# A change to a kernel

A Trainium2 kernel in raw Bass. Each change is traced through the code before it is run; then its result is given, and at the end why.

## The inputs

From the reference program:

~~~python
D_MODEL = 2048
BATCH = 1
SEQ = 512
DEPTH = 2
DEC_BATCH = 1
DEC_SEQ = 32
PAST_LEN = 512
CHUNK = 64
Q_BLOCK = 128
N_ATT_LAYERS = (DEPTH + 1) // 2
N_POOL_LAYERS = DEPTH // 2
H_A = 8
DQK = 64
DV_A = 2 * DQK
W_A = H_A * DV_A
H_B = 8
Q_LORA = 512
KV_LORA = 512
NOPE_DIM = 128
ROPE_DIM = 64
V_DIM = 128
W_B = H_B * V_DIM
ROPE_THETA = 10000.0
W_ATT = W_A + W_B
ATT_SPLITS = [W_A, 2 * W_A, 3 * W_A, 3 * W_A + Q_LORA, 3 * W_A + Q_LORA + KV_LORA,
              3 * W_A + Q_LORA + KV_LORA + ROPE_DIM]
IN_ATT = 3 * W_A + Q_LORA + KV_LORA + ROPE_DIM + W_ATT
POOL_WINDOWS = (2, 4, 8, 16)
N_POOL_GROUPS = 4
W_C = D_MODEL
POOL_GW = W_C // N_POOL_GROUPS
POOL_STATE = max(POOL_WINDOWS) - 1
EPS = 1e-6
SUBLN_EPS = 1e-5
NEG_INF = -1e30
DIFF_SCALE = DQK ** -0.5
MLA_SCALE = (NOPE_DIM + ROPE_DIM) ** -0.5
kernel_name = "chunk_causal_diffattn_mla_pool_stream_step"
~~~

The reference program's inputs, by name, type and shape:

~~~text
x_prompt: float32 [1, 512, 2048]
x_sample: float32 [1, 32, 2048]
c_prompt: float32 [1, 2048]
c_sample: float32 [1, 2048]
cache_diff_k: float32 [1, 1, 512, 8, 128]
cache_diff_v: float32 [1, 1, 512, 8, 128]
cache_mla_ckv: float32 [1, 1, 512, 512]
cache_mla_kpe: float32 [1, 1, 512, 64]
state_pool: float32 [1, 1, 15, 2048]
g_norm: float32 [2, 2048]
w_ada: float32 [2, 2048, 6144]
b_ada: float32 [2, 6144]
w_in_att: float32 [1, 2048, 6208]
w_out_att: float32 [1, 2048, 2048]
lam_q1: float32 [1, 64]
lam_k1: float32 [1, 64]
lam_q2: float32 [1, 64]
lam_k2: float32 [1, 64]
g_subln: float32 [1, 128]
g_qa: float32 [1, 512]
w_uq: float32 [1, 512, 8, 128]
w_uqr: float32 [1, 512, 8, 64]
w_uk: float32 [1, 512, 8, 128]
w_uv: float32 [1, 512, 8, 128]
g_kva: float32 [1, 512]
w_in_pool: float32 [1, 2048, 4096]
w_grp_pool: float32 [1, 4, 512, 512]
scale_pool: float32 [1, 2048]
w_out_pool: float32 [1, 2048, 2048]
g_final: float32 [2048]
~~~

## The kernel

This version passes the check below. Parts that the changes do not touch are left out, as marked.

~~~python
from contextlib import ExitStack
import math
import numpy as np
import concourse.bass as bass
from concourse import mybir
F32 = mybir.dt.float32
F32R = mybir.dt.float32r
ALU = mybir.AluOpType
ACT = mybir.ActivationFunctionType
AX = mybir.AxisListType
P = 128
D = 2048
KT = D // P
NP, NS = 512, 32
R = NP + NS
HALF = R // 2
PAST = 512
HEADS = 8
QT = NP // P
KTS = PAST // P + 1
SKEYS = PAST + NS
LORA = 512
LT = LORA // P
ZT = 32
ZQ, ZK, ZV = 8, 16, 24
GT = 16
ADA_PE = 16
ADA_P0 = 16
ADA_P1 = 48
ADA_T = 96
DQK = 64
LAM_INIT = 0.8 - 0.6 * math.exp(-0.3 * 0)
EPS, SUB_EPS = 1e-6, 1e-5
DIFF_SCALE = DQK ** -0.5
MLA_SCALE = (128 + 64) ** -0.5
MASKED = -float(2 ** 100)
WIN = (2, 4, 8, 16)
PAD = 15
PIN_BYTES = 4 * (3 * (2 * PAD + R) + R + 16)
G_KPE = ADA_PE
G_Z = G_KPE + 1
G_GATE = G_Z + ZT
G_OUT = G_GATE + GT
G_O2 = G_OUT + KT
G_PIN = G_O2 + KT
G_GRP = G_PIN + 2 * KT
G_POUT = G_GRP + 4
G_END = G_POUT + KT
CHUNKS = ADA_PE // 4
LAG = 2
DLAG = 3
NORM_AT = 8
RING = 6
def turn_of(g):
    return g // 2 - (G_KPE // 2 - 1)
class Tally:
    def __init__(self, sem):
        self.sem, self.base, self.k, self.t, self.per = sem, 0, 0, None, 0
    def loop(self, t, per):
        self.base, self.k, self.t, self.per = self.base + self.k, 0, t, per
    def end(self, count):
        assert self.k == self.per, (self.k, self.per)
        self.base, self.k, self.t, self.per = self.base + self.per * count, 0, None, 0
    def inc(self, ins):
        ins.then_inc(self.sem, 1)
        self.k += 1
        return self.base + self.k + (self.per * self.t if self.t is not None else 0)
def program(nc, xT, cT, cB, w_ada_pe, w_ada_dve, bada, gnorm, w_kpe, w_z, w_gate, w_out, w_pin, w_grp, w_pout,
# ... lines 69 to 71 left out
    x1_scr = nc.dram_tensor("x_half_scratch", (KT, P, R), F32, kind="Internal").ap()
    g_scr = nc.dram_tensor("gate_scratch", (GT, P, R), F32, kind="Internal").ap()
    d_scr = nc.dram_tensor("pool_d_scratch", (KT, P, R), F32, kind="Internal").ap()
    pg_scr = nc.dram_tensor("pool_gate_scratch", (KT, P, R), F32, kind="Internal").ap()
    keep = ExitStack()
    with keep:
        def sb(name, shape, dt=F32, scope=keep):
            return scope.enter_context(nc.sbuf_tensor(name, shape, dt))
        def sem(name):
            return keep.enter_context(nc.semaphore(name))
# ... lines 82 to 141 left out
        PS = keep.enter_context(nc.psum_tensor("banks", [P, 8, 512], F32))
# ... lines 143 to 158 left out
        cond_b = sb("cond_b", [P, 2, D], scope=ada_stack)
# ... lines 160 to 266 left out
        condb_in = sem("condb_in")
# ... lines 268 to 273 left out
        mm_done = sem("mm_done")
# ... lines 275 to 321 left out
        def vchain(dve, ins):
            dve.wait_ge(dve_step, dv.inc(ins))
        def pairs(ap):
            return ap.rearrange("(t s) p n -> s t p n", s=2)
        def tile_of(pair, s, t):
            return pair[s, bass.ds(t, 1)].rearrange("t p n -> p (t n)")
        def at(ap, k):
            return ap[:, bass.ds(k, 1), :].rearrange("p k r -> p (k r)")
        def unit(u):
            return (0, u) if u < QT else (1, 2 * QT - 1 - u)
        def lower_h0(eng, k):
            eng.wait_ge(hf_ready, k + 1)
            for c, r in GROUP_ROWS:
                ins = eng.scalar_tensor_tensor(out=h_lo[:, k, r], in0=x[:, k, r], scalar=mod[:, c, k:k + 1],
                                               in1=h_hi[:, k, r].bitcast(F32), op0=ALU.add, op1=ALU.subtract)
            ins.then_inc(h_ready, 1)
        GROUP_ROWS = ((0, slice(0, NP)), (1, slice(NP, R)))
        ML_UNITS = 8 * (HEADS // 2)
        ITEMS = 9
        I_Q, I_ROPE, I_K, I_SWAP, I_V, I_QL = 0, 2, 3, 5, 6, 8
        items_at = {0: (0,), 1: (1,), 2: (2,), 3: (3,), 4: (4,), 5: (5,), 6: (6,), 7: (7, 8)}
        def item_bank(t, k):
            pair = 2 if t else (2, 4, 6, 2, 2, 4, 6, 6, 2)[k]
            return pair + (k - I_K if k in (I_K, I_K + 1) else k - I_V if k in (I_V, I_V + 1) else 0)
        FIRST_EV = (0, 0, 0, 1, 1, 3, 3, 3, 4)
        D_UNITS = 9 * (HEADS // 2)
        def d_unit(w):
            t, k = divmod(w, 9)
            return (2 * t, None) if k == 8 else (2 * t + unit(k)[0], unit(k)[1])
        def d_last(h):
            return 9 * (h // 2) + 4 * (h % 2) + 3
        def v_step(h):
            return 9 * (h // 2) + 5 * (h % 2)
# ... lines 355 to 364 left out
        def job_bank(kind, n):
            return 4 + d_jobs.index((kind, n)) % 2
        def tev_count(kind, n):
            return sum(1 for k, _ in d_jobs[:d_jobs.index((kind, n)) + 1] if k in "vt")
        def half_slots(g):
            s, half = g % 2, slice(0, D // 2)
            if g < G_O2:
                return w_hi[:, 0, s * (D // 2):(s + 1) * (D // 2)], w_hi[:, 1, s * (D // 2):(s + 1) * (D // 2)]
            return w_hi[:, s, s * (D // 2):(s + 1) * (D // 2)], w_lo[:, s, half]
        chunk_of = ((0, 1, 2), (3, 4, 5), (6, 7))
        IN_STEPS = 13
# ... lines 376 to 378 left out
        wz2, wg2, wo2, wp2, wy2 = (pairs(a) for a in (w_z, w_gate, w_out, w_pin, w_pout))
        wd2, z2, g2 = pairs(w_ada_dve), pairs(z_out), pairs(g_scr)
        CONSTS = 16 * 16
        block = keep.enter_context(nc.Block())
        @block.sync
        def _(sp):
            sp.dma_start(cond_t[:], cT).then_inc(cond_in, 16)
            def load_w(src, slot, ready=None):
                if ready is not None:
                    sp.wait_ge(split_ready, ready)
                sp.dma_start(w_raw[:, slot], src).then_inc(raw_in[slot], 16)
            def load_ada(pair_slot, src, used=None):
                if used is not None:
                    sp.wait_ge(adr_used, used)
                sp.dma_start(w_adr[:, pair_slot], src).then_inc(adr_in[pair_slot], 16)
            for g in range(ADA_PE):
                if g >= RING:
                    sp.wait_ge(mm_done, g - RING + 1)
                sp.dma_start(ring[g % RING], w_ada_pe[g]).then_inc(ring_in[g % RING], 16)
                if g == 0:
                    sp.dma_start(cond_b[:], cB.to_broadcast((P, 2 * D)).rearrange("p (a d) -> p a d", a=2)).then_inc(condb_in, 16)
                if g < ADA_P0:
                    load_ada(g % 2, w_ada_dve[g], g - 1 if g >= 2 else None)
                if g == 1:
                    sp.dma_start(x[:], xT).then_inc(x_in, 16)
            sp.wait_ge(mm_done, G_KPE - 1)
            load_w(w_kpe, G_KPE % 2)
            for a in range(ADA_P0, ADA_P0 + 2):
                load_ada(a % 2, w_ada_dve[a], a - 1)
            sp.wait_ge(mm_done, G_KPE)
            with sp.Fori(0, ZT // 2) as t:
                for s in range(2):
                    load_w(tile_of(wz2, s, t), (G_Z + s) % 2, 2 * t + G_Z - G_KPE + s)
            sp.wait_ge(h_ready, KT + 2)
            for s in range(2):
                sp.wait_ge(stored[s], 16 * 2 * LT // 2)
# ... lines 415 to 420 left out
            def load_sg(t):
                sp.dma_start(sg[:], g_scr[HEADS + 2 * t:HEADS + 2 * t + 2].rearrange("h p r -> p h r")).then_inc(sg_in, 16)
            for t in range(HEADS // 2):
# ... lines 424 to 445 left out
                if t == 0:
                    sp.wait_ge(mm_done, G_OUT)
                    for s in range(2):
                        sp.wait_ge(stored[s], 16 * (ZT + GT) // 2)
# ... lines 450 to 464 left out
            def load_head(h):
                s = h % 2
                sp.dma_start(vd[:, s], z_out[ZV + h, :, 0:NP]).then_inc(vd_in[s], 16)
                sp.dma_start(qd[:, s], z_out[ZQ + h, :, 0:NP]).then_inc(qk_in[s], 16)
                sp.dma_start(kd[:, s], z_out[ZK + h, :, 0:NP]).then_inc(qk_in[s], 16)
            vc2 = vc.rearrange("(j p) (h e) -> h p j e", p=P, e=P)
            def load_cache(t):
                sp.dma_start(kcs[:], kc[2 * t:2 * t + 2].rearrange("h p k -> p h k")).then_inc(kc_in, 16)
            def load_vcache(t):
                for s in range(2):
                    sp.dma_start(vcs[:, s], vc2[2 * t + s]).then_inc(vc_in, 16)
# ... lines 476 to 479 left out
            def load_half(src, g):
                sp.wait_ge(split_ready, g - G_KPE)
                sp.dma_start(w_raw[:, g % 2, 0:D // 2], src).then_inc(raw_in[g % 2], 16)
            def load_x_half(n):
                if n >= 2:
                    sp.wait_ge(x1_out[n % 2], 16 * (n // 2))
                sp.dma_start(x_half[n % 2][:], xT[:, n]).then_inc(x1_in[n % 2], 16)
# ... lines 487 to 516 left out
            sp.wait_ge(dfs_od, HEADS // 2)
            sp.dma_start(cond_b[:], cB.to_broadcast((P, 2 * D)).rearrange("p (a d) -> p a d", a=2)).then_inc(condb_in, 16)
            for s in range(2):
                load_half(w_out[s][:, 0:D // 2], G_O2 + s)
            for s in range(2):
                sp.wait_ge(x1_out[s], 16 * 6)
            sp.dma_start(x[:, 0:12], x1_scr[0:12].rearrange("t p r -> p t r")).then_inc(x_in, 16)
            for s in range(2):
                sp.wait_ge(x1_out[s], 16 * KT // 2)
            sp.wait_ge(df_scaled, HEADS)
            sp.dma_start(x[:, 12:KT], x1_scr[12:KT].rearrange("t p r -> p t r")).then_inc(x_rest_in, 16)
            with sp.Fori(0, KT // 2 - 1) as t:
                for s in range(2):
                    sp.wait_ge(split_ready, 2 * t + 2 + G_O2 - G_KPE + s)
                    sp.dma_start(w_raw[:, (G_O2 + s) % 2, 0:D // 2],
                                 tile_of(wo2, s, t + 1)[:, 0:D // 2]).then_inc(raw_in[(G_O2 + s) % 2], 16)
            with sp.Fori(0, KT // 2) as t:
                for s in range(2):
                    load_w(tile_of(wp2, s, t), (G_PIN + s) % 2, 2 * t + G_PIN - G_KPE + s)
                for s in range(2):
                    sp.wait_ge(adr_used, 2 * t + (ADA_P0 + ADA_P1 + s))
                    sp.dma_start(w_adr[:, 1], tile_of(wd2, s, t + (ADA_P0 + ADA_P1) // 2)).then_inc(adr_in[s], 16)
            with sp.Fori(KT // 2, KT) as t:
                for s in range(2):
                    load_w(tile_of(wp2, s, t), (G_PIN + s) % 2, 2 * t + G_PIN - G_KPE + s)
            sp.wait_ge(adr_used, ADA_P0 + ADA_P1 + KT)
            for g in range(2):
                load_w(w_grp[g], (G_GRP + g) % 2, G_GRP - G_KPE + g)
            for g in range(4):
                sp.wait_ge(d_stored, 16 * (4 * g + 4))
                if g:
                    sp.wait_ge(d_split, 4 * g)
                sp.dma_start(d_raw[:], d_scr[4 * g:4 * g + 4].rearrange("t p r -> p t r")).then_inc(grp_in, 16)
                load_w(w_grp[g + 2] if g < 2 else w_pout[g - 2], (G_GRP + g) % 2, G_GRP + 2 - G_KPE + g)
                sp.wait_ge(pg_stored, 16 * (4 * g + 4))
                for n in range(4):
                    if g:
                        sp.wait_ge(grp_y, 4 * (g - 1) + n + 1)
                    sp.dma_start(pg[:, n], pg_scr[4 * g + n]).then_inc(pg_in[n], 16)
            with sp.Fori(1, KT // 2) as t:
                for s in range(2):
                    load_w(tile_of(wy2, s, t), (G_POUT + s) % 2, 2 * t + G_POUT - G_KPE + s)
# ... lines 559 to 592 left out
            def add_squares(n):
                pool.wait_ge(ssq_zero, n)
                with pool.Fori(0, KT // 2) as t:
                    for s in range(2):
                        pool.wait_ge(sq_ready, 2 * t + (KT * n + s + 1))
                        pool.tensor_tensor(ssq[:], ssq[:], stage[:, s], ALU.add).then_inc(sq_added, 1)
                        pool.wait_ge(sq_added, 2 * t + (KT * n + s + 1))
# ... lines 600 to 608 left out
        def _(pe):
            def small(out, lhsT, rhs, start, stop):
                return pe.matmul(out, lhsT, rhs, start=start, stop=stop)
            def row_sums(n):
                if n == 0:
                    pe.wait_ge(ones_ready, 1)
                pe.wait_ge(sq_added, KT * (n + 1))
                for a in range(2):
                    m = small(PS[:, (6 if n else 2) + a, 0:HALF], ones[:], ssq[:, a * HALF:(a + 1) * HALF], True, True)
                m.then_inc(var_ready, 1)
            pe.wait_ge(cond_ready, 1)
            def ada_turn(c):
                if c == 0:
                    pe.wait_ge(consts_in, CONSTS)
                pe.wait_ge(ada_row, c + 1)
                if c:
                    pe.wait_ge(mod_ready, c)
                for q in range(4):
                    f = 2 * (4 * c + q)
                    m = pe.transpose(PS[:, 1, f:f + 2], stage[0:2, 1, q * P:(q + 1) * P], id_t[0:2, 0:2])
                m.then_inc(ada_turned, 1)
            for g in range(ADA_PE):
# ... lines 631 to 634 left out
                for k in range(4):
                    m = small(PS[0:2, 0, :], cond_t[:, 4 * (g % 4) + k, :], ring[g % RING][:, k * 512:(k + 1) * 512],
                              g % 4 == 0 and k == 0, g % 4 == 3 and k == 3)
                m.then_inc(mm_done, 1)
                if g % 4 == 1 and c:
                    ada_turn(c - 1)
                if g == ADA_PE - 7:
                    row_sums(0)
            def tile_products(slot, k, first, last):
                ks = slice(k * P, (k + 1) * P)
                for i, (w, h) in enumerate(((w_hi, h_hi), (w_hi, h_lo), (w_lo, h_hi))):
                    for a in range(2):
                        m = small(PS[:, 2 * slot + a, 0:HALF], w[:, slot, ks], h[:, k, a * HALF:(a + 1) * HALF],
                                  first and i == 0, last and i == 2)
                return m
            def big_tile(slot, h_wait=None):
                for k in range(KT):
                    if h_wait is not None:
                        pe.wait_ge(h_ready, h_wait + k + 3)
                    m = tile_products(slot, k, k == 0, k == KT - 1)
                m.then_inc(mm_done, 1)
            def big_wait(g, twice_t=0, t=0):
                pe.wait_ge(split_ready, twice_t + (g - G_KPE + 2))
                pe.wait_ge(acc_free[g % 2], t + turn_of(g))
            def big_loop(g0, first, end):
                with pe.Fori(first, end) as t:
                    for s in range(2):
                        big_wait(g0 + s, 2 * t, t)
                        big_tile((g0 + s) % 2)
            ada_turn(CHUNKS - 1)
            big_wait(G_KPE)
            big_tile(G_KPE % 2, 0)
            big_loop(G_Z, 0, ZT // 2)
            big_loop(G_GATE, 0, GT // 2 - 1)
            big_wait(G_GATE + GT - 2)
            big_tile((G_GATE + GT - 2) % 2)
            pe.wait_ge(lat_step, 2 * (2 * LT - 1))
            pe.wait_ge(adr_used, ADA_P0 + ADA_P1)
            for a in range(2):
                for hf in range(2):
                    m = small(PS[:, 4 + 2 * a + hf, 0:HALF], ones[:], lat_sum[:, a, hf * HALF:(hf + 1) * HALF], True, True)
                m.then_inc(mq_sum, 1)
            big_wait(G_GATE + GT - 1)
            big_tile((G_GATE + GT - 1) % 2)
            pe.wait_ge(acc_free[1], turn_of(G_OUT + (G_OUT + 1) % 2))
            pe.wait_ge(mq_var, 2)
# ... lines 681 to 746 left out
            def turn(w):
                i = unit(w % 8)[1]
                pe.wait_ge(ml_norm, w + 1)
                if w == 0:
                    pe.wait_ge(ml_ev, ITEMS)
                if w >= 2:
                    pe.wait_ge(ml_pt, w - 1)
                for j in range(i + 1):
                    m = pe.transpose(PS[:, 4 + w % 2, j * P:(j + 1) * P], px[:, w % 3, j * P:(j + 1) * P], id_t[:])
                m.then_inc(ml_tr, 1)
            def weighted(dst, v_hi, v_lo, p_hi, p_lo):
                for j in range(QT):
                    for n, (v, p) in enumerate(((v_hi, p_hi), (v_lo, p_hi), (v_hi, p_lo))):
                        m = small(dst[:, P * j:NP], v(j), p[:, j, P * j:NP], j == 0 and n == 0, j == QT - 1 and n == 2)
                return m
            def values(h):
                t, s = divmod(h, 2)
                es = slice(s * P, (s + 1) * P)
                pe.wait_ge(ml_pt, 4 * h + 4)
                pe.wait_ge(ml_ev, ITEMS * t + I_V + 2)
                if h >= 2:
                    pe.wait_ge(ml_fo, h - 1)
                weighted(PS[:, 6 + s, :], lambda j: vb_his[t % 2][:, j, es], lambda j: vb_los[t % 2][:, j, es],
                         pt_hi[:, s], pt_lo[:, s]).then_inc(ml_pv, 1)
# ... lines 771 to 792 left out
            SPLIT = HALF
# ... lines 794 to 860 left out
            def bank_wait(kind, n):
                j = d_jobs.index((kind, n))
                if j >= 2:
                    before = d_jobs[j - 2]
                    if before[0] == "o":
                        pe.wait_ge(df_od, before[1] + 1)
                    elif before[0] == "s":
                        pe.wait_ge(dfs_od, before[1] + 1)
                    else:
                        pe.wait_ge(df_tev, tev_count(*before))
            def d_values_in(h):
                bank = job_bank("v", h)
                pe.wait_ge(vd_in[h % 2], 16 * (h // 2 + 1))
                bank_wait("v", h)
                for b in range(QT):
                    m = pe.transpose(PS[:, bank, b * P:(b + 1) * P], vd[:, h % 2, b * P:(b + 1) * P], id_t[:])
                m.then_inc(df_vt, 1)
# ... lines 878 to 891 left out
            def d_values(h):
                s = h % 2
                pe.wait_ge(df_tev, tev_count("t", d_last(h)))
                bank_wait("o", h)
                weighted(PS[:, job_bank("o", h), :], lambda j: vr_hi[:, s, j, :], lambda j: vr_lo[:, s, j, :],
                         ptd_hi[:, s], ptd_lo[:, s]).then_inc(df_pv, 1)
            def d_sample_values(t):
                pe.wait_ge(df_tev, tev_count("t", 9 * t + 8))
                pe.wait_ge(vc_in, 32 * t + 32)
                bank = job_bank("s", t)
                bank_wait("s", t)
                for s in range(2):
                    for j in range(KTS):
                        last = j == KTS - 1
                        m = small(PS[:, bank, NS * s:NS * s + NS], vrs[0:NS, 2 * t + s, :] if last else vcs[:, s, j, :],
                                  ptds[0:NS, j, s, :] if last else ptds[:, j, s, :], j == 0, last)
                m.then_inc(dfs_pv, 1)
            def half_products(bank, g, k, h, first, last):
                ks = slice(k * P, (k + 1) * P)
                hi, lo = half_slots(g)
                for i, (w, rows_of) in enumerate(((hi, h_hi), (hi, h_lo), (lo, h_hi))):
                    for a in range(2):
                        m = small(PS[:, bank + a, 0:HALF], w[:, ks], rows_of[:, h, a * HALF:(a + 1) * HALF],
                                  first and i == 0, last and i == 2)
                return m
            def latent_half(n, ks):
                g = G_OUT + n
                if 0 in ks:
                    pe.wait_ge(split_ready, g - G_KPE + 2)
                    pe.wait_ge(acc_free[(g - 1) % 2], turn_of(g + 1))
                for k in ks:
                    m = half_products(6, g, k, HEADS + k, k == 0, k == HEADS - 1)
                if HEADS - 1 in ks:
                    m.then_inc(mm_done, 1)
            for w in range(D_UNITS + DLAG + 1):
                if w < D_UNITS:
# ... lines 928 to 951 left out
            def widen(h):
                b = (0, 4, 6)[h % 3]
                if h >= 3:
                    pe.wait_ge(df_scaled, h - 2)
                elif h == 2:
                    pe.wait_ge(acc_free[(G_O2 - 1) % 2], turn_of(G_O2 + 1))
                for x2, rs in enumerate((rs_hi, rs_lo)):
                    for a in range(2):
                        m = small(PS[:, b + a, 0:HALF], sel_rnd[:, h, :], rs[:, a * HALF:(a + 1) * HALF], x2 == 0, x2 == 1)
                m.then_inc(df_wide, 1)
            latent_half(15, range(4, HEADS))
            pe.wait_ge(df_rs, 2)
            for h in range(4):
                widen(h)
            pe.wait_ge(split_ready, G_O2 - G_KPE + 2)
            for k in range(HEADS):
                pe.wait_ge(df_fin, k + 1)
                m = half_products(2 * (G_O2 % 2), G_O2, k, k, k == 0, k == HEADS - 1)
                if k + 4 < HEADS:
                    widen(k + 4)
            m.then_inc(mm_done, 1)
            def diff_half(g, twice_t=0, t=0):
                big_wait(g, twice_t, t)
                for k in range(HEADS):
                    m = half_products(2 * (g % 2), g, k, k, k == 0, k == HEADS - 1)
                m.then_inc(mm_done, 1)
            pe.wait_ge(df_scaled, HEADS)
            diff_half(G_O2 + 1)
            with pe.Fori(1, KT // 2) as t:
                for s in range(2):
                    diff_half(G_O2 + s, 2 * t, t)
            row_sums(1)
            for s in range(2):
                big_wait(G_PIN + s)
                big_tile((G_PIN + s) % 2, KT)
            big_loop(G_PIN, 1, KT)
            for g in range(4):
                slot = (G_GRP + g) % 2
                pe.wait_ge(split_ready, G_GRP + g - G_KPE + 2)
                d_hi, d_lo = d_halves[g]
                for n in range(4):
                    if g == 0 and n < 2:
                        pe.wait_ge(acc_free[n], turn_of(G_GRP + (G_GRP + n) % 2))
                    elif g:
                        pe.wait_ge(grp_y, 4 * (g - 1) + n + 1)
                    for k in range(4):
                        if n == 0:
                            pe.wait_ge(d_split, 4 * g + k + 1)
                        ks = slice(k * LORA + n * P, k * LORA + (n + 1) * P)
                        for i, (w, d) in enumerate(((w_hi, d_hi), (w_hi, d_lo), (w_lo, d_hi))):
                            for a in range(2):
                                m = small(PS[:, 2 * n + a, 0:HALF], w[:, slot, ks], d[:, k, a * HALF:(a + 1) * HALF],
                                          k == 0 and i == 0, k == 3 and i == 2)
                    m.then_inc(grp_mm, 1)
                pe.wait_ge(grp_mm, 4 * g + 4)
                pe.nop().then_inc(mm_done, 1)
            pe.wait_ge(grp_y, KT - 2)
            big_wait(G_POUT)
            for k in range(KT):
                pe.wait_ge(y_ready, k + 1)
                m = tile_products(G_POUT % 2, k, k == 0, k == KT - 1)
            m.then_inc(mm_done, 1)
            big_wait(G_POUT + 1)
            big_tile((G_POUT + 1) % 2)
            big_loop(G_POUT, 1, KT // 2)
            row_sums(2)
        def parts(ap_rows):
            return ((0, slice(0, HALF), slice(0, HALF), 0), (1, slice(0, NP - HALF), slice(HALF, NP), 0),
                    (1, slice(NP - HALF, HALF), slice(NP, R), 1))
        @block.scalar
        def _(act):
            act.wait_ge(cond_in, 16)
            act.activation(cond_t[:], cond_t[:], ACT.Silu).then_inc(cond_ready, 1)
            act.wait_ge(condb_in, 16)
            act.activation(cond_b[:], cond_b[:], ACT.Silu).then_inc(condb_ready, 1)
            def square(k, dst):
                act.activation(dst, at(x, k), ACT.Square).then_inc(sq_ready, 1)
            def root(n):
                act.activation(act_tmp[0:1, n + 2:n + 3], ones[0:1, 0:1], ACT.Sqrt)
                act.wait_ge(var_eps, n + 1)
                act.activation(rstd[:], rstd[:], ACT.Sqrt).then_inc(std_ready, 1)
            def affine0(q):
                act.wait_ge(mod_ready, q + 1)
                for k in range(4 * q, 4 * q + 4):
                    act.wait_ge(x_normed, k + 1)
                    for c, r in GROUP_ROWS:
                        ins = act.activation(x[:, k, r], x[:, k, r], ACT.Identity, scale=aff[:, c, k:k + 1])
                    ins.then_inc(xn_ready, 1)
                for k in range(4 * q, 4 * q + 4):
                    act.wait_ge(xn_ready, k + 1)
                    for c, r in GROUP_ROWS:
                        ins = act.activation(h_hi[:, k, r], x[:, k, r], ACT.Identity, bias=mod[:, c, k:k + 1])
                    ins.then_inc(hf_ready, 1)
            def affine1():
                with act.Fori(0, KT // 4) as t:
                    for s in range(4):
                        act.wait_ge(xn_ready, 4 * t + (KT + s + 1))
                        for c, r in GROUP_ROWS:
                            ins = act.activation(at(h_hi, 4 * t + s)[:, r], scaled_x[s][:, r], ACT.Identity,
                                                 bias=mod[:, c, bass.ds(4 * t + (3 * KT + s), 1)])
                        ins.then_inc(hf_ready, 1)
            act.wait_ge(ones_ready, 1)
            for c in range(CHUNKS):
                if c == CHUNKS - 1:
                    affine0(2)
                act.wait_ge(mm_done, 4 * c + 4)
                if c:
                    act.wait_ge(ada_turned, c)
# ... lines 1060 to 1076 left out
            act.activation(lam_w[:, 2:4], lam_w[:, 0:2], ACT.Exp).then_inc(lam_exp, 1)
            act.wait_ge(mm_done, G_KPE + 1)
            act.activation(rows(kpe[:]), acc[G_KPE % 2], ACT.Copy).then_inc(acc_free[G_KPE % 2], 1)
            def load_ada(t, s, a):
                act.wait_ge(adr_used, 2 * t + (a + 1))
                act.dma_start(w_adr[:, a % 2], tile_of(wd2, s, t + (a // 2 + 1))).then_inc(adr_in[a % 2], 16)
            def store_loop(g0, first, end, func, out2, base, ada=None):
                with act.Fori(first, end) as t:
                    for s in range(2):
                        if ada is not None:
                            load_ada(t, s, ada + s)
                        slot = (g0 + s) % 2
                        act.wait_ge(mm_done, 2 * t + (g0 + s + 1))
                        act.activation(rows(stage[:, s]), acc[slot], func).then_inc(acc_free[slot], 1)
                        act.wait_ge(acc_free[slot], t + turn_of(g0 + s + 2))
                        act.dma_start(tile_of(out2, s, t), stage[:, s]).then_inc(stored[s], 16)
                    for s in range(2):
                        act.wait_ge(stored[s], 16 * t + (base + 16))
            store_loop(G_Z, 0, ZT // 2, ACT.Copy, z2, 0, ADA_P0)
            store_loop(G_GATE, 0, GT // 2 - 1, ACT.Silu, g2, 16 * ZT // 2, ADA_P0 + ZT)
            def last_gate(s):
                g = G_GATE + GT - 2 + s
                act.wait_ge(mm_done, g + 1)
                act.activation(rows(stage[:, s]), acc[g % 2], ACT.Silu).then_inc(acc_free[g % 2], 1)
                act.wait_ge(acc_free[g % 2], turn_of(g + 2))
                act.dma_start(g_scr[GT - 2 + s], stage[:, s]).then_inc(stored[s], 16)
# ... lines 1103 to 1129 left out
            def out_hi(h):
                act.wait_ge(ml_fo, h + 1)
                act.activation(h_hi[:, HEADS + h, 0:NP], fo[:], ACT.Copy).then_inc(ml_o_hi, 1)
# ... lines 1133 to 1171 left out
            def split_hi(h):
                s = h % 2
                act.wait_ge(qk_in[s], 32 * (h // 2 + 1))
                if h >= 2:
                    act.wait_ge(df_score, d_last(h - 2) + 1)
                act.activation(qd_hi[:, s], qd[:, s], ACT.Copy).then_inc(df_hi, 1)
                act.activation(kd_hi[:, s], kd[:, s], ACT.Copy).then_inc(df_hi, 1)
            def half_hi(g, t2=0, t=0):
                act.wait_ge(raw_in[g % 2], 16 * t + 16 * (g // 2 + 1 - ADA_PE // 2))
                act.wait_ge(mm_done, t2 + (g - 1))
                act.activation(half_slots(g)[0], w_raw[:, g % 2, 0:D // 2], ACT.Copy).then_inc(w_upper, 1)
            def store_half(n):
                act.wait_ge(x1_added, n + 1)
                act.dma_start(x1_scr[n], x_half[n % 2][:]).then_inc(x1_out[n % 2], 16)
            def evict_half(n):
                g = G_OUT + n
                act.wait_ge(mm_done, g + 1)
                if n >= 2:
                    act.wait_ge(x1_added, n - 1)
                for bank, cols, r, c in parts(R):
                    ins = act.activation(y_half[n % 2][:, r], PS[:, 6 + bank, cols], ACT.Identity,
                                         scale=mod[:, c, 2 * KT + n:2 * KT + n + 1])
                ins.then_inc(acc_free[g % 2], 1)
# ... lines 1195 to 1276 left out
            def upper(h):
                act.wait_ge(df_scaled, h + 1)
                act.activation(h_hi[:, h], od[:, h], ACT.Copy).then_inc(df_upper, 1)
# ... lines 1280 to 1285 left out
            def gated(t, g0, n, gate_tile, ada=None, halves=False):
                for s in range(2):
                    if ada is not None:
                        load_ada(t, s, ada + s)
                    slot = (g0 + s) % 2
                    act.wait_ge(mm_done, 2 * t + (g0 + s + 1))
                    act.wait_ge(sq_added, 2 * t + (KT * n + s - 1))
                    for bank, cols, r, c in parts(R):
                        ins = act.activation(stage[:, s, r], PS[:, 2 * slot + bank, cols], ACT.Identity,
                                             scale=mod[:, c, bass.ds(2 * t + (gate_tile + s), 1)])
                    ins.then_inc(acc_free[slot], 1)
                    if halves:
                        half_hi(g0 + s + 2, 2 * t, t)
                    act.wait_ge(x_new, 2 * t + (KT * (n - 1) + s + 1))
                    square(2 * t + s, stage[:, s])
            with act.Fori(0, KT // 2 - 1) as t:
                gated(t, G_O2, 1, 2 * KT, halves=True)
            with act.Fori(KT // 2 - 1, KT // 2) as t:
                gated(t, G_O2, 1, 2 * KT)
            root(1)
            affine1()
            act.wait_ge(condb_in, 32)
            act.activation(cond_b[:], cond_b[:], ACT.Silu).then_inc(condb_ready, 1)
            act.wait_ge(pad_zero, 1)
            def u_and_gate(t, last):
                us, gs = G_PIN % 2, (G_PIN + 1) % 2
                act.activation(u_ext[:, PAD + NP:2 * PAD + NP], at(pool_pre, t), ACT.Copy)
                act.wait_ge(mm_done, 2 * t + (G_PIN + 1))
                for bank, cols, r, c in parts(R):
                    off = PAD + r.start + PAD * c
                    ins = act.activation(u_ext[:, off:off + r.stop - r.start], PS[:, 2 * us + bank, cols], ACT.Copy)
                ins.then_inc(acc_free[us], 1)
                act.wait_ge(d_ready, t + 1)
                act.dma_start(d_scr[bass.ds(t, 1)].rearrange("t p r -> p (t r)"), d_st[:]).then_inc(d_stored, 16)
                act.wait_ge(mm_done, 2 * t + (G_PIN + 2))
                act.activation(rows(stage[:, 1]), acc[gs], ACT.Silu).then_inc(acc_free[gs], 1)
                act.wait_ge(acc_free[gs], t + turn_of(G_PIN + 3))
                act.dma_start(pg_scr[bass.ds(t, 1)].rearrange("t p r -> p (t r)"), stage[:, 1]).then_inc(pg_stored, 16)
                if not last:
                    act.wait_ge(pg_stored, 16 * t + 16)
            with act.Fori(0, KT - 1) as t:
                u_and_gate(t, False)
            with act.Fori(KT - 1, KT) as t:
                u_and_gate(t, True)
            act.wait_ge(mm_done, G_GRP)
            def upper_d(g):
                act.wait_ge(grp_in, 16 * g + 16)
                for k in range(4):
                    act.activation(d_halves[g][0][:, k], d_raw[:, k], ACT.Copy).then_inc(d_upper, 1)
# ... lines 1335 to 1345 left out
        def _(dve):
            dve.memset(ssq[:], 0.0).then_inc(split_ready, 1)
            dve.wait_ge(split_ready, 1)
            def row_scale(n):
                dve.wait_ge(var_ready, n + 1)
                sums = PS[:, 6:8, 0:HALF] if n else PS[:, 2:4, 0:HALF]
                dve.tensor_scalar(rows(rstd[:]), sums, 1.0 / D, EPS, ALU.mult, ALU.add).then_inc(var_eps, 1)
                if n < 2:
                    dve.memset(ssq[:], 0.0).then_inc(ssq_zero, 1)
                    dve.wait_ge(ssq_zero, n + 1)
                dve.wait_ge(std_ready, n + 1)
                vchain(dve, dve.reciprocal(rstd[:], rstd[:]))
            def add_bias(a, b):
                for c in range(2):
                    ins = dve.tensor_tensor(mod[:, c, a:b], mod[:, c, a:b], bada_t[:, a:b], ALU.add)
                vchain(dve, ins)
            def fold_scale(n, k0=0, k1=KT):
                a = (3 * n + 1) * KT
                for c in range(2):
                    ins = dve.scalar_tensor_tensor(out=aff[:, c, k0:k1], in0=mod[:, c, a + k0:a + k1], scalar=1.0,
                                                   in1=gnorm_t[:, n, k0:k1], op0=ALU.add, op1=ALU.mult)
                vchain(dve, ins)
            def split(g, t2=0, t=0):
                slot = g % 2
                dve.wait_ge(raw_in[slot], 16 * t + 16 * (g // 2 + 1 - ADA_PE // 2))
                dve.wait_ge(mm_done, t2 + (g - 1))
                vchain(dve, dve.tensor_copy(w_hi[:, slot], w_raw[:, slot]))
                dve.tensor_tensor(w_lo[:, slot], w_raw[:, slot], w_hi[:, slot].bitcast(F32),
                                  ALU.subtract).then_inc(split_ready, 1)
            def make_h1():
                with dve.Fori(0, KT // 4) as t:
                    dve.wait_ge(h_ready, 4 * t + (KT + 2))
                    def scaled(s):
                        for c, r in GROUP_ROWS:
                            ins = dve.scalar_tensor_tensor(out=scaled_x[s][:, r], in0=at(x, 4 * t + s)[:, r],
                                                           scalar=aff[:, c, bass.ds(4 * t + s, 1)], in1=rstd[:, r],
                                                           op0=ALU.mult, op1=ALU.mult)
                        ins.then_inc(xn_ready, 1)
                    def lower(s):
                        dve.wait_ge(hf_ready, 4 * t + (KT + s + 1))
                        for c, r in GROUP_ROWS:
                            ins = dve.scalar_tensor_tensor(out=at(h_lo, 4 * t + s)[:, r], in0=scaled_x[s][:, r],
                                                           scalar=mod[:, c, bass.ds(4 * t + (3 * KT + s), 1)],
                                                           in1=at(h_hi, 4 * t + s)[:, r].bitcast(F32),
                                                           op0=ALU.add, op1=ALU.subtract)
                        ins.then_inc(h_ready, 1)
                    for s in range(3):
                        scaled(s)
                    lower(0)
                    scaled(3)
                    for s in range(1, 4):
                        lower(s)
                dve.wait_ge(h_ready, 2 * KT + 2)
            def ada_tile(a, t2, t, buf=None):
                slot = a % 2
                dve.wait_ge(adr_in[slot], 16 * t + 16 * (a // 2 + 1))
                for c in range(2):
                    ins = dve.tensor_tensor_reduce(ada_junk, w_adr[:, slot if buf is None else buf], cond_b[:, c, :], 1.0, 0.0, ALU.mult, ALU.add,
                                                   ada_acc[:, c:c + 1])
                    if c == 0:
                        vchain(dve, ins)
                ins.then_inc(adr_used, 1)
                dve.wait_ge(adr_used, t2 + a + 1)
                vchain(dve, dve.tensor_copy(mod[:, :, bass.ds(t2 + (ADA_PE + a), 1)].rearrange("p c k -> p (c k)"),
                                            ada_acc[:]))
# ... lines 1411 to 1415 left out
            ins.then_inc(masks_ready, 1)
            dve.wait_ge(condb_ready, 1)
            for i in range(2):
                dve.memset(ada_acc[:, i:i + 1], 0.0).then_inc(h_ready, 1)
            dve.wait_ge(h_ready, 2)
            def shifts(q):
                dve.wait_ge(ada_turned, q + 1)
                ks = slice(4 * q, 4 * q + 4)
                turned = PS[:, 1, 8 * q:8 * q + 8].rearrange("p (t c) -> p c t", c=2)
                for c in range(2):
                    ins = dve.tensor_tensor(mod[:, c, ks], turned[:, c, :], bada_t[:, ks], ALU.add)
                vchain(dve, ins)
                dve.memset(ada_acc[:, 0:1], 0.0).then_inc(mod_ready, 1)
                dve.wait_ge(mod_ready, q + 1)
# ... lines 1430 to 1445 left out
            shifts(CHUNKS - 1)
            dve.wait_ge(mm_done, ADA_PE)
            split(G_KPE)
            for k in range(3, KT):
# ... lines 1450 to 1485 left out
            dve.memset(lam_in[:, 0, 0:1], 0.0).then_inc(qps_free, 1)
            dve.wait_ge(mm_done, G_OUT)
            for s in range(2):
                dve.wait_ge(acc_free[s], turn_of(G_OUT + (G_OUT + s) % 2))
# ... lines 1490 to 1531 left out
            def finish(h):
                t, s = divmod(h, 2)
                dve.wait_ge(ml_pv, h + 1)
                dve.wait_ge(sg_in, 16 * (t + 1))
                if h:
                    dve.wait_ge(ml_fin, h + 1)
                dve.tensor_tensor(fo[:], PS[:, 6 + s, :], sg[:, s, 0:NP], ALU.mult).then_inc(ml_fo, 1)
                dve.wait_ge(ml_o_hi, h + 1)
                dve.tensor_tensor(h_lo[:, HEADS + h, 0:NP], fo[:], h_hi[:, HEADS + h, 0:NP].bitcast(F32),
                                  ALU.subtract).then_inc(ml_fin, 1)
# ... lines 1542 to 1576 left out
            def halves_of_h(src, hi, lo, done):
                vchain(dve, dve.tensor_copy(hi, src))
                dve.tensor_tensor(lo, src, hi.bitcast(F32), ALU.subtract).then_inc(done, 1)
# ... lines 1580 to 1594 left out
            def split_lo(h):
                s = h % 2
                dve.wait_ge(df_hi, 2 * h + 1)
                dve.tensor_tensor(qd_lo[:, s], qd[:, s], qd_hi[:, s].bitcast(F32), ALU.subtract).then_inc(df_lo, 1)
                dve.wait_ge(df_hi, 2 * h + 2)
                dve.tensor_tensor(kd_lo[:, s], kd[:, s], kd_hi[:, s].bitcast(F32), ALU.subtract).then_inc(df_lo, 1)
            def half_lo(g, t2=0, t=0):
                hi, lo = half_slots(g)
                dve.wait_ge(w_upper, t2 + (g - G_OUT + 1))
                dve.tensor_tensor(lo, w_raw[:, g % 2, 0:D // 2], hi.bitcast(F32), ALU.subtract).then_inc(split_ready, 1)
# ... lines 1605 to 1694 left out
            for h in range(HEADS + 1):
# ... lines 1696 to 1701 left out
                if h:
                    dve.wait_ge(df_upper, h)
                    dve.tensor_tensor(h_lo[:, h - 1], od[:, h - 1], h_hi[:, h - 1].bitcast(F32),
                                      ALU.subtract).then_inc(df_fin, 1)
            def update(g, t2, t, n, k, slot):
                dve.wait_ge(acc_free[g % 2], t + turn_of(g + 2))
                dve.tensor_tensor(at(x, t2 + k), at(x, t2 + k), stage[:, slot], ALU.add).then_inc(x_new, 1)
            half_lo(G_O2 + 1)
            dve.wait_ge(x_in, 32)
            with dve.Fori(0, KT // 2 - 2) as t:
                for s in range(2):
                    update(G_O2 + s, 2 * t, t, 1, s, s)
                    half_lo(G_O2 + s + 2, 2 * t, t)
            dve.wait_ge(x_rest_in, 16)
            for k in range(KT - 4, KT):
                update(G_O2 + k, 0, 0, 1, k, k % 2)
                if k < KT - 2:
                    half_lo(G_O2 + k + 2)
                if k == KT - 2:
                    split(G_PIN)
            dve.memset(lam_in[:, 0, 0:1], 0.0).then_inc(pad_free, 1)
            fold_scale(1)
            row_scale(1)
            make_h1()
            us = G_PIN % 2
            first, samp = slice(PAD, PAD + NP), slice(2 * PAD + NP, 2 * PAD + R)
            dve.wait_ge(condb_ready, 2)
            for grp, w in enumerate(WIN):
                with dve.Fori(4 * grp, 4 * grp + 4) as t:
                    t0 = t - 4 * grp
                    dv.loop(t0, 2 + grp + 1 + 1 + 1 + (4 if grp < 2 else 0))
                    dve_t2 = 2 * t
                    split(G_PIN + 1, dve_t2, t)
                    if grp < 2:
                        ada_tile(ADA_P0 + ADA_P1, dve_t2, t, 1)
                    dve.wait_ge(acc_free[us], t + turn_of(G_PIN + 2))
                    width = 2 * PAD + R
                    src = u_ext
                    for step, dst in zip(range(grp + 1), (w2, w4, w2, w4)):
                        lag = 1 << step
                        lo = 2 * lag - 1
                        vchain(dve, dve.tensor_tensor(dst[:, lo:width], src[:, lo:width], src[:, lo - lag:width - lag], ALU.add))
                        src = dst
                    dve.scalar_tensor_tensor(out=d_st[:, NP:R], in0=src[:, samp], scalar=1.0 / w, in1=u_ext[:, samp],
                                             op0=ALU.mult, op1=ALU.subtract)
                    dve.tensor_tensor(fix[:], src[:, PAD:PAD + 16], rcount_t[:, grp, :], ALU.mult)
                    vchain(dve, dve.scalar_tensor_tensor(out=d_st[:, 0:NP], in0=src[:, first], scalar=1.0 / w,
                                                         in1=u_ext[:, first], op0=ALU.mult, op1=ALU.subtract))
                    dve.tensor_tensor(d_st[:, 0:16], fix[:], u_ext[:, PAD:PAD + 16], ALU.subtract)
                    last = pool_last[:, bass.ds(t, 1), :, :].rearrange("p t a k -> p (t a) k")
                    dve.tensor_copy(last[:, 0, :], u_ext[:, NP:PAD + NP])
                    vchain(dve, dve.tensor_copy(last[:, 1, :], u_ext[:, PAD + R:2 * PAD + R]))
                    dve.memset(lam_in[:, 0, 0:1], 0.0).then_inc(d_ready, 1)
                    split(G_PIN + 2, dve_t2, t)
                    if grp < 2:
                        ada_tile(ADA_P0 + ADA_P1 + 1, dve_t2, t, 1)
                    dve.wait_ge(d_stored, 16 * t + 16)
                dv.end(4)
                if grp == 1:
                    add_bias(ADA_PE + ADA_P0 + ADA_P1, ADA_T)
            def lower_d(g):
                for k in range(4):
                    dve.wait_ge(d_upper, 4 * g + k + 1)
                    dve.tensor_tensor(d_halves[g][1][:, k], d_raw[:, k], d_halves[g][0][:, k].bitcast(F32),
                                      ALU.subtract).then_inc(d_split, 1)
            def group_out(q):
                n = q % 4
                if q < KT:
                    dve.wait_ge(pg_in[n], 16 * (q // 4 + 1))
                    dve.wait_ge(grp_mm, q + 1)
                    if q >= 2:
                        dve.wait_ge(y_ready, q - 1)
                    dve.scalar_tensor_tensor(out=rows(stage[:, q % 2]), in0=PS[:, 2 * n:2 * n + 2, 0:HALF],
                                             scalar=scale_v[:, q:q + 1], in1=rows(pg[:, n]),
                                             op0=ALU.mult, op1=ALU.mult).then_inc(grp_y, 1)
                if q:
                    dve.wait_ge(y_upper, q)
                    dve.tensor_tensor(h_lo[:, q - 1], stage[:, (q - 1) % 2], h_hi[:, q - 1].bitcast(F32),
                                      ALU.subtract).then_inc(y_ready, 1)
            dve.wait_ge(mm_done, G_GRP)
            lower_d(0)
            dve.wait_ge(pg_stored, 16 * KT)
            for g in range(4):
                split(G_GRP + g + 1)
                group_out(4 * g)
                if g < 3:
                    lower_d(g + 1)
                for n in range(1, 4):
                    group_out(4 * g + n)
                dve.memset(lam_in[:, 0, 0:1], 0.0).then_inc(acc_free[(G_GRP + g) % 2], 1)
            group_out(KT)
            with dve.Fori(0, KT // 2 - 1) as t:
                dv.loop(t, 2)
                for s in range(2):
                    split(G_POUT + s + 1, 2 * t, t)
                    update(G_POUT + s, 2 * t, t, 2, s, s)
            dv.end(KT // 2 - 1)
            split(G_END - 1)
            for k in range(KT - 2, KT):
                update(G_POUT + k, 0, 0, 2, k, k % 2)
            row_scale(2)
            for k in range(KT):
                dve.scalar_tensor_tensor(out=x[:, k], in0=x[:, k], scalar=gfin_v[:, k:k + 1], in1=rstd[:],
                                         op0=ALU.mult, op1=ALU.mult).then_inc(y_fin, 1)
def tables():
# ... lines 1807 to 1810 left out
    cos, sin = np.tile(np.cos(ang), (4, 1)), np.tile(np.sin(ang), (4, 1))
# ... lines 1812 to 1828 left out
    def tiles(w):
        k, n = w.shape
        return np.ascontiguousarray(w.reshape(k // P, P, n // P, P).transpose(2, 1, 0, 3)).reshape(n // P, P, k)
    def vec(v):
        return np.ascontiguousarray(v.reshape(-1, P).T)
    def featT(a):
        return np.ascontiguousarray(a.T.reshape(-1, P, a.shape[0]).transpose(1, 0, 2))
# ... lines 1836 to 1875 left out
_ARGS = ("xT cT cB w_ada_pe w_ada_dve bada gnorm w_kpe w_z w_gate w_out w_pin w_grp w_pout lamv gsub gqa gkva w_uq w_uqr "
         "w_ukT w_uv w_uk w_uv2 scale_pool gfin kc vc ckvT ckv kpeT poolT cosT sinT swap ident rcount lamsel selc selr").split()
_OUTS = (("y", (KT, P, R)), ("z", (ZT, P, R)), ("ckv_new", (LT, P, R)), ("kpe_new", (DQK, R)), ("pool_new", (P, KT, 2, PAD)))
def kernel(**inputs):
# ... lines 1880 to 1884 left out
    for name in _ARGS:
        a = np.ascontiguousarray(laid[name])
        arrays[f"in_{name}"] = a
        args.append(nc.dram_tensor(f"in_{name}", a.shape, mybir.dt.from_np(a.dtype), kind="ExternalInput").ap())
    for name, shape in _OUTS:
        args.append(nc.dram_tensor(f"out_{name}", shape, F32, kind="ExternalOutput").ap())
# ... lines 1891 to 1898 left out
    C = np.ascontiguousarray
# ... lines 1900 to 1905 left out
~~~

## The check

Each version is built for the chip and then run in the instruction-level simulator with its race detector on. The run must end, and the outputs must be finite and agree with the reference within bounds. A version can fail by a data race, a semaphore race, a deadlock, NaN or inf, wrong values, a read of memory that it has not written, or a refusal by the build. The simulator fills memory that was never written with NaN and refuses most reads of bytes that still belong to an earlier tile.

## Change 1, to the kernel above

~~~diff
--- before.py
+++ after.py
@@ -530,13 +530,14 @@
                     sp.wait_ge(split_ready, 2 * t + 2 + G_O2 - G_KPE + s)
                     sp.dma_start(w_raw[:, (G_O2 + s) % 2, 0:D // 2],
                                  tile_of(wo2, s, t + 1)[:, 0:D // 2]).then_inc(raw_in[(G_O2 + s) % 2], 16)
+            for s in range(2):
+                load_w(w_pin[s], (G_PIN + s) % 2, G_PIN - G_KPE + s)
             with sp.Fori(0, KT // 2) as t:
-                for s in range(2):
-                    load_w(tile_of(wp2, s, t), (G_PIN + s) % 2, 2 * t + G_PIN - G_KPE + s)
                 for s in range(2):
                     sp.wait_ge(adr_used, 2 * t + (ADA_P0 + ADA_P1 + s))
                     sp.dma_start(w_adr[:, 1], tile_of(wd2, s, t + (ADA_P0 + ADA_P1) // 2)).then_inc(adr_in[s], 16)
-            with sp.Fori(KT // 2, KT) as t:
+                    load_w(tile_of(wp2, s, t + 1), (G_PIN + s) % 2, 2 * t + G_PIN + 2 - G_KPE + s)
+            with sp.Fori(KT // 2 + 1, KT) as t:
                 for s in range(2):
                     load_w(tile_of(wp2, s, t), (G_PIN + s) % 2, 2 * t + G_PIN - G_KPE + s)
             sp.wait_ge(adr_used, ADA_P0 + ADA_P1 + KT)
@@ -647,10 +648,8 @@
                         m = small(PS[:, 2 * slot + a, 0:HALF], w[:, slot, ks], h[:, k, a * HALF:(a + 1) * HALF],
                                   first and i == 0, last and i == 2)
                 return m
-            def big_tile(slot, h_wait=None):
+            def big_tile(slot):
                 for k in range(KT):
-                    if h_wait is not None:
-                        pe.wait_ge(h_ready, h_wait + k + 3)
                     m = tile_products(slot, k, k == 0, k == KT - 1)
                 m.then_inc(mm_done, 1)
             def big_wait(g, twice_t=0, t=0):
@@ -663,7 +662,10 @@
                         big_tile((g0 + s) % 2)
             ada_turn(CHUNKS - 1)
             big_wait(G_KPE)
-            big_tile(G_KPE % 2, 0)
+            for k in range(KT):
+                pe.wait_ge(h_ready, k + 3)
+                m = tile_products(G_KPE % 2, k, k == 0, k == KT - 1)
+            m.then_inc(mm_done, 1)
             big_loop(G_Z, 0, ZT // 2)
             big_loop(G_GATE, 0, GT // 2 - 1)
             big_wait(G_GATE + GT - 2)
@@ -983,7 +985,12 @@
             row_sums(1)
             for s in range(2):
                 big_wait(G_PIN + s)
-                big_tile((G_PIN + s) % 2, KT)
+            for k in range(KT):
+                pe.wait_ge(h_ready, KT + k + 3)
+                for s in range(2):
+                    m = tile_products((G_PIN + s) % 2, k, k == 0, k == KT - 1)
+                    if k == KT - 1:
+                        m.then_inc(mm_done, 1)
             big_loop(G_PIN, 1, KT)
             for g in range(4):
                 slot = (G_GRP + g) % 2
@@ -1300,12 +1307,12 @@
                     square(2 * t + s, stage[:, s])
             with act.Fori(0, KT // 2 - 1) as t:
                 gated(t, G_O2, 1, 2 * KT, halves=True)
+            act.wait_ge(condb_in, 32)
+            act.activation(cond_b[:], cond_b[:], ACT.Silu).then_inc(condb_ready, 1)
             with act.Fori(KT // 2 - 1, KT // 2) as t:
                 gated(t, G_O2, 1, 2 * KT)
             root(1)
             affine1()
-            act.wait_ge(condb_in, 32)
-            act.activation(cond_b[:], cond_b[:], ACT.Silu).then_inc(condb_ready, 1)
             act.wait_ge(pad_zero, 1)
             def u_and_gate(t, last):
                 us, gs = G_PIN % 2, (G_PIN + 1) % 2
@@ -1721,6 +1728,7 @@
                     split(G_PIN)
             dve.memset(lam_in[:, 0, 0:1], 0.0).then_inc(pad_free, 1)
             fold_scale(1)
+            split(G_PIN + 1)
             row_scale(1)
             make_h1()
             us = G_PIN % 2
@@ -1731,7 +1739,7 @@
                     t0 = t - 4 * grp
                     dv.loop(t0, 2 + grp + 1 + 1 + 1 + (4 if grp < 2 else 0))
                     dve_t2 = 2 * t
-                    split(G_PIN + 1, dve_t2, t)
+                    split(G_PIN + 2, dve_t2, t)
                     if grp < 2:
                         ada_tile(ADA_P0 + ADA_P1, dve_t2, t, 1)
                     dve.wait_ge(acc_free[us], t + turn_of(G_PIN + 2))
@@ -1752,7 +1760,7 @@
                     dve.tensor_copy(last[:, 0, :], u_ext[:, NP:PAD + NP])
                     vchain(dve, dve.tensor_copy(last[:, 1, :], u_ext[:, PAD + R:2 * PAD + R]))
                     dve.memset(lam_in[:, 0, 0:1], 0.0).then_inc(d_ready, 1)
-                    split(G_PIN + 2, dve_t2, t)
+                    split(G_PIN + 3, dve_t2, t)
                     if grp < 2:
                         ada_tile(ADA_P0 + ADA_P1 + 1, dve_t2, t, 1)
                     dve.wait_ge(d_stored, 16 * t + 16)
@@ -1782,12 +1790,13 @@
             lower_d(0)
             dve.wait_ge(pg_stored, 16 * KT)
             for g in range(4):
-                split(G_GRP + g + 1)
                 group_out(4 * g)
                 if g < 3:
                     lower_d(g + 1)
                 for n in range(1, 4):
                     group_out(4 * g + n)
+                if g < 3:
+                    split(G_GRP + g + 2)
                 dve.memset(lam_in[:, 0, 0:1], 0.0).then_inc(acc_free[(G_GRP + g) % 2], 1)
             group_out(KT)
             with dve.Fori(0, KT // 2 - 1) as t:
~~~

### Trace

1. The hunks, in the diff's order.
 - SP, P_in weights: pair 0 is loaded before the loop. Loop trips 0..7 interleave `w_adr[:, 1]` loads with `w_raw` loads of pair `t + 1`, and the tail loop starts at 9. It touches `raw_in`, `split_ready`, `adr_used`, `adr_in`.
 - PE: `big_tile` loses `h_wait`, and the kpe tile gets an inline loop with `h_ready` waits.
 - PE: tiles 97 and 98 are computed k by k together, in banks 2,3 and 0,1, with `mm_done`.
 - ACT: the second Silu of `cond_b` moves ahead of the last `gated` trip (`condb_in`, `condb_ready`).
 - DVE: `split(G_PIN + 1)` comes before `row_scale(1)`, and the splits in the pool loop move one tile ahead.
 - DVE: group-loop splits become `G_GRP + g + 2`, at the end of trips 0..2.

2. Constants: G_KPE=16, G_O2=81, G_PIN=97, G_GRP=129, G_POUT=133, G_END=149. The first memset gives `split_ready` 1, so after the split of tile g the value is g-14. A load of tile g must wait for g-16, meaning split(g-2). `turn_of(g)` is g//2-7.

3. SP counts. Tile 97 waits 81 and tile 98 waits 82, each the split of the tile two back. The loop uses `2 * t + G_PIN + 2 - G_KPE + s`: t=0 gives 83, 84 for tiles 99, 100; t=4 gives 91, 92 for 107, 108; t=7 gives 97, 98 for 113, 114. The tail at t=9 gives 99, 100 for tiles 115, 116, and at t=15 gives 111, 112 for 127, 128. Pairs 1..8 and then 9..15 leave neither gap nor repeat, and the largest dynamic index is 15. `w_pin[s]` is indexed as `w_out[s]` and `w_grp[g]` are.

4. Does the new interleaving on SP close a cycle? Trip t, s=0: `adr_used` ≥ 2t+64, the ada load, then tile 99+2t after split(97+2t). At s=1, `adr_used` ≥ 2t+65 comes from `ada_tile` 64+2t, which DVE runs after split(99+2t). That raw tile was issued just before on SP. Tile 100+2t then waits 84+2t, set by split(98+2t). DVE takes it later in the same trip. At t=0 the three values are 64, 83 and 65; at t=7 they are 78, 97 and 79. Every prerequisite lies earlier in both streams. The buffer `w_adr[:, 1]` is refilled only after the previous `adr_used`, so no reader is overwritten.

5. DVE splits before the pool loop. split(98) waits `raw_in[0]` ≥ 16*(49+1-8)=672, the 42nd load of slot 0, and `mm_done` ≥ 97, so tile 96 is finished. Could PE need something that DVE gives only after this split? `diff_half(96)` needs `half_lo(96)` (`split_ready` 82) and the eviction of tile 94. DVE has passed both, since `update` for k=15 waits the eviction of 96 itself. The full-width write of `w_hi[:, 0]` and `w_lo[:, 0]` therefore follows the last half product. The raw load of 98 follows `half_lo(96)`, which itself follows ACT's read through `w_upper`. No cycle and no overwrite appears there.

6. Could anything used by `row_scale` or `make_h1` share `w_hi[:, 0]` or `w_lo[:, 0]`? That span is newly occupied during `make_h1`. The printed names are `rstd`, `ssq`, `x`, `aff`, `mod`, `h_hi`, `h_lo` and `scaled_x`. The definition of `scaled_x` is in lines left out, so its place cannot be read. No printed line puts it in the weight slots. This stays an unseen dependency and is not counted as a fault.

7. Pool loop. `split(G_PIN + 2, dve_t2, t)` waits `raw_in[1]` ≥ 16t+672 and `mm_done` ≥ 2t+98; at t=0 that is tile 97 done, at t=8 tile 113, at t=15 tile 127. `split(G_PIN + 3, ...)` waits `mm_done` ≥ 2t+99, so tile 98 at t=0 and tile 128 at t=15. Each target slot has lost its last reader. At t=15 the split tiles are 129 and 130, whose raw loads wait 113 and 114, set at t=14 by splits 127 and 128. SP's `adr_used` ≥ 80 before them is met at t=7.

8. Does DVE wait for PE work that needs this same trip? At t=0, tiles 97 and 98 need splits 83 and 84, both before the loop. At t=15 tile 128 needs `split_ready` 114 (t=14) and `acc_free[0]` from ACT's eviction of 126, which needs `d_ready` 15, also from t=14 before that trip's second split. The counts close. The Tally expects 5+grp chained steps, plus 4 in groups 0 and 1: two splits, grp+1 adds, two more chains and, in those two groups, two per ada tile, as before. The new split(98) is counted outside any loop.

9. PE pair. Both `big_wait` calls now precede the products: `split_ready` 83 and 84, `acc_free[1]` ≥ 41, `acc_free[0]` ≥ 42, the last being the eviction of 96. The h waits run 19 at k=0, 27 at k=8 and 34 at k=15, matching 2 memsets plus 16 old and 16 new increments. Do two open accumulation groups clear each other? The Trainium skill's PSUM page limits the clear to one bank and its quadrants; the groups sit in banks 2,3 and 0,1, and each bank gets `start` only at k=0, i=0. `mm_done` rises to 98 after tile 97's last matmul and to 99 after tile 98's, and the TensorE page has matmuls completing in order. `h_hi` and `h_lo` stay stable for both.

10. The kpe loop waits k+3 and increments once, which equals the old `big_tile(G_KPE % 2, 0)`. Both callers that passed `h_wait` are replaced, and the other calls give only a slot.

11. ACT Silu. `condb_in` 32 comes from a DMA that SP issues before the x reloads and all of the P_in work. The wait right in front of it is `dfs_od`, already behind. Silu in place follows that load, and DVE's reader still waits `condb_ready` 2. The last `gated` trip keeps its own waits. Since the data was already resident through `make_h1` in the earlier version, no tenant of those bytes lies in between.

12. Group phase. DVE enters with `split_ready` 116. At the ends of trips 0, 1, 2 it splits 131, 132, 133, waiting `mm_done` 130, 131, 132, given by PE's nops after groups 0, 1, 2. Those nops follow a wait on `grp_mm`, so they mark completion. Raw loads: 131 waits 115, 132 waits 116, 133 waits 117 (end of trip 0), 134 waits 118 (end of trip 1).

13. Is SP's chain free of a cycle? DVE's `lower_d(3)` in trip 2 needs SP's fourth `d_raw` load. That follows the tile-133 load (117, met), the pg waits up to `grp_y` 8 (DVE trip 1) and `d_split` 12 (DVE trip 1). `lower_d(2)` in trip 1 needs SP's third load, which follows tile 132's wait at 116 and `grp_y` 4. PE group 2 needs 117, met after trip 0; group 3 needs 118. All are earlier.

14. P_out: tile 133 needs 119 from the trip-2 split. `acc_free[1]` reaches 59 after group 2. The next split, 134, waits `mm_done` 133, after group 3. Increment counts on `acc_free` are untouched. Banks 4 to 7 for group 0 are protected by `split_ready` 115, reached in trip 15, long after the ada tiles ended in trip 7.

15. Weighing: counts, slots and banks agree, and no cycle was found. The riskiest new access is the early write of `w_hi[:, 0]`/`w_lo[:, 0]` by split(98); its readers are closed by `dve.wait_ge(mm_done, t2 + (g - 1))` at 97. The remaining doubt is the unseen placement of `scaled_x`. The forecast is that the version passes.

Verdict before the run: it passes the check (chance of passing: 87 in 100).

### Result

The version passed the check. It also gave the right result on a Trainium2 chip.

## Why change 1 passed

A near version deadlocked:

~~~text
DeadlockException: Deadlock detected!
simulate(): machine quiescent with 6 timeline(s) still parked — deadlock:
  Core 0: DVE waits for SP, SP waits for DVE.
  The program has branches, so an instruction said to be still to come may never run.
  Core 0: DVE is stuck at I-9879 (FusedRegOps, just before kernel.py:1378): raw_in1 (Sem106) is 656 and must be >= 672. SP I-431 (DMACopy, kernel.py:389) adds 16 on each pass of its loop, and SP is stuck in that loop at I-9794; 5 more instructions would add to it.
[cut]
~~~

From that version to this one:

~~~diff
--- before.py
+++ after.py
@@ -531,11 +531,12 @@
                     sp.dma_start(w_raw[:, (G_O2 + s) % 2, 0:D // 2],
                                  tile_of(wo2, s, t + 1)[:, 0:D // 2]).then_inc(raw_in[(G_O2 + s) % 2], 16)
+            for s in range(2):
+                load_w(w_pin[s], (G_PIN + s) % 2, G_PIN - G_KPE + s)
             with sp.Fori(0, KT // 2) as t:
-                for s in range(2):
-                    load_w(tile_of(wp2, s, t), (G_PIN + s) % 2, 2 * t + G_PIN - G_KPE + s)
                 for s in range(2):
                     sp.wait_ge(adr_used, 2 * t + (ADA_P0 + ADA_P1 + s))
                     sp.dma_start(w_adr[:, 1], tile_of(wd2, s, t + (ADA_P0 + ADA_P1) // 2)).then_inc(adr_in[s], 16)
-            with sp.Fori(KT // 2, KT) as t:
+                    load_w(tile_of(wp2, s, t + 1), (G_PIN + s) % 2, 2 * t + G_PIN + 2 - G_KPE + s)
+            with sp.Fori(KT // 2 + 1, KT) as t:
                 for s in range(2):
                     load_w(tile_of(wp2, s, t), (G_PIN + s) % 2, 2 * t + G_PIN - G_KPE + s)
~~~

The place most easily broken is the first pool trip on DVE. `split(G_PIN + 2, dve_t2, t)` now runs before `ada_tile(ADA_P0 + ADA_P1, dve_t2, t, 1)`. At t=0 it splits tile 99 and waits for `raw_in[1]` ≥ 16*(49+1-8) = 672.

SP's second `w_adr` load waits for `adr_used` ≥ 65, which only `ada_tile` 64 gives, after that split. So tile 99 must be loaded before that wait. The line `load_w(tile_of(wp2, s, t + 1), ...)`, placed inside the `s` loop after the s=0 ada load, does this. It waits for `split_ready` 83, from split(97), already behind. Tiles 97 and 98 are loaded before the loop.

The near version kept both loads of pair t at the head of the trip. After tile 97 `raw_in[1]` is 16*41 = 656, and tile 99 would come only in trip 1, behind the wait for 65. The message shows these values: `raw_in1` is 656 and must be >= 672, DVE waits for SP and SP for DVE, SP stuck in its loop. SP's stuck instruction is likely the `adr_used` wait; the message does not name its semaphore. The rule comes from the code: each stream must reach the increment before the wait that depends on it.

The trace in hindsight. The forecast was right. Step 4 decided it: it followed SP's wait 2t+65 back through `ada_tile` 64+2t to split(99+2t), and found that raw tile "issued just before on SP". That is the cycle in which the near version stopped. 

Step 15 ranks the early write by split(98) as the riskiest access, while the near run points to step 4's ordering; the write is closed as stated, by `mm_done` 97. Step 6 rested on left-out lines, the place of `scaled_x`; the pass settles that doubt for the simulator, and the right result on the chip agrees. Step 11's claim that `cond_b` has no other tenant in between leans on the earlier version, and the pass supports it.

To carry over. When a consumer's splits move one tile ahead of its other work, check that the loading queue issues that tile before any wait met only by work behind the split; test the first trip with real semaphore values.
